# A change to a kernel

A Trainium2 kernel in raw Bass. Each change is traced through the code before it is run; then its result is given, and at the end why.

## The inputs

From the reference program:

~~~python
D_MODEL = 1024
BATCH = 1
SEQ = 4096
DEPTH = 1
N_MIXERS = 2
GRID_W = 64
N_FOURIER_GROUPS = 4
FOURIER_GROUP_DIM = D_MODEL // N_FOURIER_GROUPS
N_HEADS = 16
HEAD_DIM = D_MODEL // N_HEADS
WIN_ROWS = 8
WIN_COLS = 16
N_EXPERTS = 32
N_GROUPS = 4
EXPERTS_PER_GROUP = N_EXPERTS // N_GROUPS
TOP_K = 2
D_EXPERT = D_MODEL // 2
ROUTE_BLOCK = 256
DEEPNORM_ALPHA = (2 * DEPTH) ** 0.25
DEEPNORM_BETA = (8 * DEPTH) ** -0.25
LN_EPS = 1e-5
N_FOURIER_LAYERS = (DEPTH + N_MIXERS - 1) // N_MIXERS
N_NA_LAYERS = DEPTH // N_MIXERS
kernel_name = 'hybrid_fnet_natten_grouped_moe_deepnorm'
_drawn_inputs = setup_inputs
def setup_inputs(seed: int = 0) -> dict:
    key = jax.random.key(seed)
    ks = jax.random.split(key, 14)
    f32 = jnp.float32
    def nrm(k, shape, scale):
        return jax.random.normal(k, shape, f32) * scale
    d_inv = D_MODEL ** -0.5
    return {
        'x': nrm(ks[0], (BATCH, SEQ, D_MODEL), 1.0),
        'fourier_w_in': nrm(ks[1], (N_FOURIER_LAYERS, D_MODEL, D_MODEL), d_inv),
        'fourier_w_out': nrm(ks[2], (N_FOURIER_LAYERS, D_MODEL, D_MODEL), d_inv * DEEPNORM_BETA),
        'na_w_qkv': nrm(ks[3], (N_NA_LAYERS, D_MODEL, 3 * D_MODEL), d_inv),
        'na_rpb': nrm(ks[4], (N_NA_LAYERS, N_HEADS, 2 * WIN_ROWS - 1, 2 * WIN_COLS - 1), 0.02),
        'na_w_out': nrm(ks[5], (N_NA_LAYERS, D_MODEL, D_MODEL), d_inv * DEEPNORM_BETA),
        'router_w': nrm(ks[6], (D_MODEL, N_EXPERTS), d_inv),
        'router_b': nrm(ks[7], (N_EXPERTS,), 0.01),
        'expert_w_gate': nrm(ks[8], (DEPTH, N_EXPERTS, D_MODEL, D_EXPERT), d_inv),
        'expert_w_up': nrm(ks[9], (DEPTH, N_EXPERTS, D_MODEL, D_EXPERT), d_inv),
        'expert_w_down': nrm(ks[10], (DEPTH, N_EXPERTS, D_EXPERT, D_MODEL), D_EXPERT ** -0.5 * DEEPNORM_BETA),
        'ln_g': 1.0 + nrm(ks[11], (DEPTH, 2, D_MODEL), 0.02),
        'ln_b': nrm(ks[12], (DEPTH, 2, D_MODEL), 0.02),
    }
def setup_inputs(seed=0):
    import zlib
    import numpy as np
    out = dict(_drawn_inputs(seed))
    spreads = {}
    factors = {}
    for name, (base, spread) in spreads.items():
        noise = np.random.default_rng([zlib.crc32(name.encode()), seed]).standard_normal(out[name].shape)
        drawn = base * np.exp(spread * noise) if base else spread * noise
        out[name] = __import__('jax').numpy.asarray(drawn.astype(out[name].dtype))
    for name, factor in factors.items():
        out[name] = (out[name] * factor).astype(out[name].dtype)
    return out
~~~

## The kernel

This version passes the check below. Parts that the changes do not touch are left out, as marked.

~~~python
from contextlib import ExitStack
import numpy as np
import concourse.bass as bass
from concourse import mybir
P = 128
S, D = 4096, 1024
N2 = S // P
GROUP_DIM = 256
NG = D // GROUP_DIM
CH = D // P
HALF = 512
E, EG, EPG = 32, 4, 8
F = 512
FC = F // P
PAIRS = P // 2
GROUPS = PAIRS // 4
TILES = S // P
LANES = P // 2
UNIT, MIDDLE, NARROW = 320, 288, 256
LISTS = E + EG
CAP = 35 * P
FILL = 512
STARTS = -(-S // UNIT)
MAX_UNITS = 2 * S // UNIT + E
# ... lines 25 to 30 stand in the diff
ARENA = 16512
ALPHA = 2.0 ** 0.25
EPS = 1e-5
F32 = mybir.dt.float32
F32R = mybir.dt.float32r
I32 = mybir.dt.int32
ALU = mybir.AluOpType
ACT = mybir.ActivationFunctionType
AX = mybir.AxisListType.X
ds = bass.ds
def shape_constants():
    n1 = np.arange(P)[:, None]
    f1 = np.zeros((P, P))
    for p in range(PAIRS):
        f1[:, 2 * p] = np.cos(2 * np.pi * n1[:, 0] * p / P)
        f1[:, 2 * p + 1] = -np.sin(2 * np.pi * n1[:, 0] * p / P)
    f1[:, 1] = np.cos(np.pi * n1[:, 0])
    f1 /= np.sqrt(S * GROUP_DIM)
    def freqs(p):
        return np.arange(N2) * (P // 2) if p == 0 else p + P * np.arange(N2)
    m2 = np.zeros((P, PAIRS // 2, 2, 2, N2))
    n2 = np.arange(N2)[:, None]
    for p in range(PAIRS):
        th = 2 * np.pi * n2 * freqs(p)[None, :] / S
        c, s = np.cos(th), np.sin(th)
        q, j = p // 2, p % 2
        re, im = slice(j * 64, j * 64 + 32), slice(j * 64 + 32, j * 64 + 64)
        if p:
            m2[re, q, 0, j], m2[im, q, 0, j] = c, s
            m2[re, q, 1, j], m2[im, q, 1, j] = -s, c
        else:
            m2[re, q, 0, j, 0::2], m2[im, q, 0, j, 1::2] = c[:, 0::2], c[:, 1::2]
            m2[re, q, 1, j, 0::2], m2[im, q, 1, j, 1::2] = -s[:, 0::2], -s[:, 1::2]
            alt = (-1.0) ** n2[:, 0]
            m2[re, q, 0, j, 0] = (1 + alt) / 2
            m2[re, q, 1, j, 0] = (1 - alt) / 2
# ... lines 67 to 78 left out
    before = (np.arange(P)[:, None] < np.arange(P)[None, :]) * 1.0
# ... lines 80 to 88 left out
    at, cols, off = {}, [], 0
    for name, a in parts:
        a = a.reshape(P, -1)
        at[name] = (off, off + a.shape[1])
# ... lines 93 to 96 left out
def own_wait(eng, sem, value, gate):
    eng.wait_ge(sem, value)
    eng.sem_inc(gate, 1)
PASSES = ((0, 0), (0, 1), (1, 0))
class Steps:
    def __init__(self, eng, sem):
        self.eng, self.sem, self.start, self.k = eng, sem, 0, 0
    def begin(self, start):
        self.start, self.k = start, 0
# ... lines 106 to 129 left out
def trunk_kernel(nc, x, w_in, w_out, router_w, router_b, w_gate, w_up, w_down, ln_g, ln_b,
                 consts, const_at, m2, row_of, out):
    yd = nc.dram_tensor("first_stage", [P, N2, D], F32).ap()
    hd = nc.dram_tensor("h_rows", [S + FILL, D], F32).ap()
    lists = nc.dram_tensor("token_lists", [LISTS * CAP + P, 2], I32).ap()
    acc = nc.dram_tensor("sums", [S + FILL + P, D], F32).ap()
    with ExitStack() as ctx:
        def at(name, kib, cols, dt=F32):
            t = nc.alloc_sbuf_tensor_at(name, [P, cols], dt, offset=ARENA + int(kib * 1024))
            return t[:, :]
# ... lines 140 to 146 left out
        def sem(name):
            return ctx.enter_context(nc.semaphore(name))
        A = [at("a_hi", 0, CH * D, F32R), at("a_lo", 32, CH * D, F32R)]
        B = [at("b_hi", 64, CH * D, F32R), at("b_lo", 96, CH * D, F32R)]
        A, B = ([v.rearrange("p (c n) -> p c n", c=CH) for v in w] for w in (A, B))
        fold_t = at("fold", 0, CH * D)
        ych_t = at("ych", 32, 4 * D)
        xch_t = at("xch", 48, 4 * D)
        w_in_t = at("w_in_s", 64, CH * D)
        w_out_t = at("w_out_s", 96, CH * D)
        foldT_t = at("foldT", 128, CH * D)
        T_t = at("T", 160, CH * D)
        midT, T128 = at("midT", 192, D), at("T128", 196, D)
        xt_t = [at("xt_hi", 128, 2 * D, F32R), at("xt_lo", 136, 2 * D, F32R)]
        yt_t = at("yt", 144, 4 * D)
        rows_t = at("rows", 160, 4 * D)
        hT_t = at("hT", 176, 2 * D)
        lng, lnb = at("lng", 184, D), at("lnb", 188, D)
        edge = [at("edge_hi", 176, D, F32R), at("edge_lo", 180, D, F32R)]
        edge = [v.rearrange("p (c n) -> p c n", c=CH) for v in edge]
        cmp = at("cmp", 148, E * STARTS).rearrange("p (e j) -> p e j", e=E)
        upick, ucum, ubase = at("upick", 152, E), at("ucum", 188, E), at("ubase", 152.25, E)
        ucol = at("ucol", 152.5, 8)
        gt = [at(f"gt{i}", 188.25 + i / 32, EG) for i in range(7)]
        gti = at("gti", 188.5, EG, I32)
        lcol = at("lcol", 188.75, 4)
        lrow_f = [at(f"lrow_f{i}", 189 + i / 4, LANES)[0:1, :] for i in range(4)]
        grow = Row(192, 200)
        rw, m2s = grow.take("rw", CH * E), grow.take("m2s", 2 * 2 * P)
        def chunks(name, kib, n):
            return at(name, kib, n * F, F32R).rearrange("p (c f) -> p c f", c=n)
        wu = [chunks(f"wu_{n}", kib, CH) for n, kib in (("hi", 0), ("lo", 16))]
        wd = [at(f"wd_{n}", kib, FC * D, F32R).rearrange("p (c f) -> p c f", c=FC)
              for n, kib in (("hi", 32), ("lo", 48))]
        wg = [chunks(f"wg_{n}", kib, CH) for n, kib in (("hi", 64), ("lo", 80))]
        yrow = [at("yrow_a", 96, D), at("yrow_b", 100, D), at("yrow_c", 188, D)[0:LANES, :]]
        wraw = at("wraw", 104, SLOTS * D).rearrange("p (s d) -> p s d", s=SLOTS)
        mxT = [at(f"mxT_{n}", kib, CH * UNIT, F32R).rearrange("p (c n) -> p c n", c=CH)
               for n, kib in (("hi", 128), ("lo", 138))]
        sgate = at("sgate", 148, FC * UNIT).rearrange("p (c n) -> p c n", c=FC)
        hid = at("hid", 153, 2 * UNIT).rearrange("p (b n) -> p b n", b=2)
        hidT = at("hidT", 155.5, 2 * FC * UNIT, F32R).rearrange("p (h c n) -> p h c n", h=2, c=FC)
        ycross = at("ycross", 166, D)[0:LANES, :]
        hidC = at("hidC", 170, FC * P, F32R).rearrange("p (c n) -> p c n", c=FC)
# ... lines 191 to 196 stand in the diff
        rowix = keep.take("rowix", TILES, I32)
        base = keep.take("base", LISTS)
        utab = keep.take("utab", 5 * LANES + 3, I32)[0:1, :]
        ent_t = [keep.take(n, 6, I32) for n in ("ent_in", "ent_next", "ent_now")]
        rowg = keep.take("rowg", 4, I32)
        eps = keep.take("eps", 2)
        eps_c, eps2_c = eps[:, 0:1], eps[:, 1:2]
        rb = keep.take("rb", E)
        mid = keep.take("mid", CH * NG)
        lent3 = keep.take("lent3", 6, I32)
        lent_in_t, lent, pad_d = (lent3[:, 2 * i:2 * i + 2] for i in range(3))
        lents_t = keep.take("lents", 2 * FB, I32)
        pad_at = keep.byte / 1024
        padl = [keep.take(n, 2 * CAP // P, I32) for n in ("pad_e", "pad_g")]
        keep.take("ltab_end", 8)
        ltab = at("ltab", pad_at, LANES + LN_COLS + 2, I32)[0:1, :]
        def small(name, *dims):
            v = (keep if name.startswith("ln") else grow).take(name, int(np.prod(dims)))
            if len(dims) == 2:
                return v.rearrange("p (a b) -> p a b", a=dims[0])
            if len(dims) == 3:
                return v.rearrange("p (a b c) -> p a b c", a=dims[0], b=dims[1])
            return v
        lnst, lnmv = small("lnst", LB, 2, 6), small("lnmv", LB, 2)
        ln_cols = small("ln_cols", 3 * LB)
        lnstd, lnrs, lnsh = (ln_cols[:, LB * i:LB * i + LB] for i in range(3))
        desti = [grow.take(f"desti{b}", 6, I32) for b in range(2)]
        payg = [grow.take(f"payg{b}", 12, I32) for b in range(2)]
        scT = grow.take("scT", 2 * P)[0:E, :]
        sc, sel, sel2, eq = (small(n, 2, E) for n in ("sc", "sel", "sel2", "eq"))
        rank, msum = (small(n, 2, LISTS) for n in ("rank", "msum"))
        onehot = [small("onehot0", 2, E), small("onehot1", 2, E)]
        top = [small("top0", 2, EG), small("top1", 2, EG)]
        kmax, gsum, geq = (small(n, 2, EG) for n in ("kmax", "gsum", "geq"))
        gmax, gden = small("gmax", 2), small("gden", 2)
# ... lines 232 to 235 left out
        f1, ident, before, ones = (cview(n) for n in ("f1", "ident", "before", "ones"))
# ... lines 237 to 262 left out
        pairs = [ctx.enter_context(nc.psum_tensor(f"ps{i}", [P, D], F32)) for i in range(4)]
# ... lines 264 to 277 left out
        x_in = [sem("x_in0"), sem("x_in1")]
        y1_out = [sem("y1_out0"), sem("y1_out1")]
        job_ps, job_act, job_dve = sem("job_ps"), sem("job_act"), sem("job_dve")
        yt_in = [sem("yt_in0"), sem("yt_in1")]
        rows_in = [sem("rows_in0"), sem("rows_in1")]
        xj_ps, xj_ev = sem("xj_ps"), sem("xj_ev")
        q_ps, p_ps, q_ev, p_ev = (sem(n) for n in ("q_ps", "p_ps", "q_ev", "p_ev"))
        var_ok, std_ok, hg_ok, h_ok = (sem(n) for n in ("var_ok", "std_ok", "hg_ok", "h_ok"))
        h_out = [sem("h_out0"), sem("h_out1")]
        lg_ps, sg_ok, st_ps, m_ok, rk_ps, rk_ev, gate_ok, dest_ok = (
            sem(n) for n in ("lg_ps", "sg_ok", "st_ps", "m_ok", "rk_ps", "rk_ev", "gate_ok", "dest_ok"))
        list_out, glist_out = ([sem(f"{n}{b}") for b in range(2)] for n in ("list_out", "glist_out"))
        pad_made, pad_out = sem("pad_made"), sem("pad_out")
        ln_in, rowg_ok, payg_ok = (sem(n) for n in ("ln_in", "rowg_ok", "payg_ok"))
        dve_step = sem("dve_step")
        dve_gate, pool_gate, pe_gate = sem("dve_gate"), sem("pool_gate"), sem("pe_gate")
        edge_ok, edge_read, edge_zero = sem("edge_ok"), sem("edge_read"), sem("edge_zero")
        tab_ok = sem("tab_ok")
        utab_made, utab_ps = sem("utab_made"), sem("utab_ps")
        ab_ps, ab_hi, ab_lo, xl_ev = sem("ab_ps"), sem("ab_hi"), sem("ab_lo"), sem("xl_ev")
        wraw_in = [sem(f"wraw_in{n}") for n in range(SLOTS)]
        whi_ok, wlo_ok = sem("whi_ok"), sem("wlo_ok")
        sp_gate = sem("sp_gate")
        entries_in, entries_c_in, ent_ok, entc_ok = (
            sem(n) for n in ("entries_in", "entries_c_in", "ent_ok", "entc_ok"))
        xrow_in, xcrow_in, y_out, yc_out = (sem(n) for n in ("xrow_in", "xcrow_in", "y_out", "yc_out"))
        g_ps, u_ps, x_ps, xc_ps, xh_ev, xch_ev, xlo_ev, xclo_ev = (
            sem(n) for n in ("g_ps", "u_ps", "x_ps", "xc_ps", "xh_ev", "xch_ev", "xlo_ev", "xclo_ev"))
        silu_ok, hid_ok, hh_ev, hl_ev, hch_ev, hcl_ev = (
            sem(n) for n in ("silu_ok", "hid_ok", "hh_ev", "hl_ev", "hch_ev", "hcl_ev"))
        y0_ps, y1_ps, yc_ps, ya_ok, yd_ok, yx_ok, yc_ok = (
            sem(n) for n in ("y0_ps", "y1_ps", "yc_ps", "ya_ok", "yd_ok", "yx_ok", "yc_ok"))
        ln2_in = sem("ln2_in")
        lcol_made, ltab_ps, ltab_ok = (sem(n) for n in ("lcol_made", "ltab_ps", "ltab_ok"))
        lent_in, lrow_in, lrow_out = sem("lent_in"), sem("lrow_in"), sem("lrow_out")
        lent_ok, lvar_ok, lstd_ok, lgain_ok, lfin_ok = (
# ... lines 314 to 321 stand in the diff
        STEPS = N2 // 4
        B_JOBS, AB_JOBS = 2 * CH, 4 * CH
        def s1_bank(n):
            return (n + 4) % 6
        def s1_free(n):
            b = s1_bank(n)
            return JOB_S1 + n - 6 if n >= 6 else b + (32 if b < 4 else 24)
        def ab_bank(k):
            if k < B_JOBS:
                return 6 + k % 2
            a = (k - B_JOBS) % 8
            return a if a >= 6 else s1_bank(2 * N2 - 6 + a)
        def phase0_dst(j):
            h = slice(j % 2 * HALF, (j % 2 + 1) * HALF)
            if j < JOB_TR - 2:
                return T[:, j // 8, j % 8 // 2, h]
            if j < JOB_TR:
                return T128[0:NG, h]
            t = j - JOB_TR
            return foldT[:, t // 8, t % 8 // 2, h] if t < 16 else midT[0:NG, h]
        def ab_dst(j, part):
            return (B, A)[j // B_JOBS][part][:, j % B_JOBS // 2, j % 2 * HALF:(j % 2 + 1) * HALF]
        def s2_bank(jj):
            return psX[jj % 3]
        def turn_bank(jj):
            return psX[(jj + 4) % 3]
        def last_bank(jj):
            return psX[1 + jj % 2]
        def s2_src(jj):
            return s2_bank(jj).rearrange("p (c q m n) -> p c q m n", c=2, q=2, m=2)
        def s2_dst(part, m, jj):
            return xt[part][:, m, 2 * jj:2 * jj + 2, :].rearrange("p c (q n) -> p c q n", q=2)
        def piece(part, j):
            if j < GU_PIECES:
                w = (wg, wu)[j // 4][part]
                return w[:, 2 * (j % 4):2 * (j % 4) + 2, :].rearrange("p c f -> p (c f)")
# ... lines 358 to 364 left out
        def batches(eng):
            return eng.value_load(ltab[:, LANES + LN_COLS:LANES + LN_COLS + 1], min_val=1, max_val=-(-MAX_LN // FB))
# ... lines 367 to 383 left out
        def _(sp):
            for b in range(2):
                sp.sem_inc(y1_out[b], 16)
# ... lines 387 to 475 left out
            own_wait(sp, ent_ok, 1, sp_gate)
            load_entries(unit_row(sp, 1))
            sp.dma_start(lng2, bcast(ln_g[1], P)).then_inc(ln2_in, 16)
            sp.dma_start(lnb2, bcast(ln_b[1], P)).then_inc(ln2_in, 16)
            sp.wait_ge(ltab_ok, 1)
            for b in range(2):
                own_wait(sp, glist_out[b], 32 * (GROUPS // 2), sp_gate)
            def load_unit(u, more):
                e = unit_expert(sp, u)
                for j in range(PIECES):
                    load_piece(u, e, j)
                    if j == 0:
                        tile = ln_slot(u)
                        own_wait(sp, lent_ok, u, sp_gate)
                        load_ln_tile(tile)
                    if j == 3 and more:
                        row = unit_row(sp, u + 1)
                        own_wait(sp, ent_ok, u + 1, sp_gate)
# ... lines 494 to 499 left out
            with sp.Fori(0, batches(sp)) as i:
                own_wait(sp, batch_ok, i + 1, sp_gate)
                for b in range(FB):
                    start = ln_start(sp, first_tile + FB * i + b + 1)
                    sp.dma_start(lents[:, b, :], lists[ds(start, P), :]).then_inc(lents_in, 16)
            own_wait(sp, batch_ok, batches(sp) + 1, sp_gate)
        @block.tensor
        def _(pe):
# ... lines 508 to 608 left out
            def product_half(ps, m, w, h, edge_row=False):
                cols = slice(h * HALF, (h + 1) * HALF)
                if edge_row:
                    for n, (l, r) in enumerate(PASSES):
# ... lines 613 to 615 left out
                for n, (l, r) in enumerate(PASSES):
# ... lines 617 to 657 left out
            def turn_scores(g, dst=psS):
                own_wait(pe, sg_ok, g + 1, pe_gate)
# ... lines 660 to 712 left out
            for k, col in enumerate((0, 1, 2, 6)):
# ... lines 714 to 721 left out
            pe.sem_inc(y1_ps, 2)
            pe.sem_inc(yc_ps, 2)
# ... lines 724 to 738 left out
            def gate_or_up(ps, w, k, n):
                for i, (l, r) in enumerate(PASSES):
# ... lines 741 to 760 left out
            def down(u, t, h, done):
                cols = slice(h * HALF, (h + 1) * HALF)
                for i, (l, r) in enumerate(PASSES):
# ... lines 764 to 776 left out
            def unit(u, more):
# ... lines 778 to 804 left out
                if more:
                    pe.wait_ge(xlo_ev, 4 * u + 7)
                    next_wide = unit_wide(pe, u + 1)
                    with pe.If(next_wide > 0):
                        gathered = wides_to(pe, u + 1)
                        own_wait(pe, xcrow_in, 16 * gathered, pe_gate)
                        turn_xc()
                    with pe.Else():
                        pe.sem_inc(xc_ps, 1)
# ... lines 814 to 822 left out
                with pe.Else():
                    pe.sem_inc(yc_ps, 2)
# ... lines 825 to 837 left out
            with pe.Else():
                turn_first()
                pe.sem_inc(xc_ps, 1)
            all_units(pe, unit)
        @block.scalar
        def _(act):
# ... lines 844 to 882 left out
            def group(g, b, last=False):
# ... lines 884 to 889 left out
                nc.scalar.activation(lnstd[:, 0:2], lnmv[:, 0:2, 1], ACT.Sqrt, bias=eps_c).then_inc(std_ok, 1)
# ... lines 891 to 915 left out
            def take_xc(u):
# ... lines 917 to 919 left out
                with act.Else():
                    act.sem_inc(xch_ev, 1)
# ... lines 922 to 925 left out
            def ln_deviation(u):
                act.wait_ge(lvar_ok, u + 1)
                nc.scalar.activation(lnstd[:, 0:1], lnmv[:, 0, 1:2], ACT.Sqrt, bias=eps2_c).then_inc(lstd_ok, 1)
# ... lines 929 to 933 left out
            def unit(u, more):
# ... lines 935 to 945 left out
                    act.wait_ge(hid_ok, 4 * u + k + 1)
                    nc.scalar.copy(hidT[:, 0, k, :], hid[:, k % 2, :]).then_inc(hh_ev, 1)
                if more:
                    turn_x(u + 1, 0)
                    turn_x(u + 1, 1)
                act.wait_ge(hh_ev, 4 * u + 4)
                nc.scalar.copy(hidC[:, :, 0:LANES], hidT[:, 0, :, NARROW:UNIT].bitcast(F32)).then_inc(hch_ev, 1)
                if more:
                    split(u + 1, 4)
                y_half(u, 0)
                if more:
                    turn_x(u + 1, 2)
                    split(u + 1, 5)
                    turn_x(u + 1, 3)
                y_half(u, 1)
                if more:
                    take_xc(u + 1)
                    split(u + 1, 6)
                    split(u + 1, 7)
                with act.If(wide > 0):
                    y_cross(u, 0)
                    y_cross(u, 1)
                with act.Else():
                    act.sem_inc(yx_ok, 2)
            for j in range(4):
                split(0, j)
            empty_turn(tr_base(GROUPS), GROUPS - 1)
            scores(GROUPS - 1)
            act.wait_ge(p_ps, GROUPS)
            for j in range(4, SLOTS):
                split(0, j)
            act.wait_ge(tab_ok, 1)
            for k in range(4):
                turn_x(0, k)
            take_xc(0)
# ... lines 981 to 993 stand in the diff
            link = step.link
            nc.vector.memset(eps_c, EPS)
            nc.vector.memset(eps2_c, EPS / ALPHA ** 2)
            nc.vector.memset(base[:, :], 0.0)
            dve.wait_ge(pad_made, 3)
            nc.vector.tensor_scalar(padl[0], padl[0], FILL - 1, S, ALU.bitwise_and, ALU.bitwise_or
                                    ).then_inc(pad_made, 1)
            nc.vector.tensor_scalar(padl[1], padl[1], S - 1, 0, ALU.bitwise_and, ALU.bitwise_or
                                    ).then_inc(pad_made, 1)
            def fold_even():
                dve.wait_ge(wi_in, 16)
                nc.vector.tensor_tensor(foldq[:, 0, :, 1:P], w_in_g[:, :, 1:P],
                                        w_in_g[:, :, GROUP_DIM - 1:P:-1], ALU.add).then_inc(folded_e, 1)
                nc.vector.tensor_copy(foldq[:, 0, :, 0:1], w_in_g[:, :, 0:1]).then_inc(folded_e, 1)
                nc.vector.tensor_copy(midv.rearrange("p c g -> p (c g)").rearrange("p (q o) -> p q o", o=1),
                                      w_in_g[:, :, P:P + 1]).then_inc(folded_e, 1)
            def empty(dst, src, j):
                dve.wait_ge(job_ps, j + 1)
                nc.vector.tensor_copy(dst, src).then_inc(job_dve, 1)
            for j in range(1, JOB_S1, 2):
                if j == 11:
                    fold_even()
                dst = phase0_dst(j)
                empty(dst, bank[j % 8][0:dst.shape[0], :], j)
            def take_lo(k):
                dve.wait_ge(ab_hi, k + 1)
                nc.vector.tensor_tensor(ab_dst(k, 1), bank[ab_bank(k)], ab_dst(k, 0).bitcast(F32),
                                        ALU.subtract).then_inc(ab_lo, 1)
            for i in range(STEPS):
                for b in range(2):
                    dve.wait_ge(y1_out[b], 16 * i + 16)
                    for n in range(8 * i + 4 * b + 1, 8 * i + 4 * b + 4, 2):
                        empty(ych[:, b, n % 4 // 2, HALF:D], bank[s1_bank(n)], JOB_S1 + n)
                    take_lo(2 * i + b)
            for b in range(2):
# ... lines 1029 to 1034 left out
            def empty_s2(g):
                for jj in range(4):
                    dve.wait_ge(xj_ev, s2_base(g) + jj + 1)
                    for m in range(2):
                        a = nc.vector.tensor_tensor(s2_dst(1, m, jj), s2_src(jj)[:, :, :, m, :],
                                                    s2_dst(0, m, jj).bitcast(F32), ALU.subtract)
                    a.then_inc(xl_ev, 1)
            def statistics(src, s):
                nc.vector.bn_stats(lnst[:, s, 0, :], src[:, 0:HALF])
                link(nc.vector.bn_stats(lnst[:, s, 1, :], src[:, HALF:D]))
                dve.sem_inc(dve_gate, 1)
                return nc.vector.bn_aggr(lnmv[:, s, :], lnst[:, s].rearrange("p h w -> p (h w)"))
            def rows_cross(g, b, i):
                dve.wait_ge(q_ps, g + 1)
                dve.wait_ge(rows_in[b], 32 * i + 32)
                nc.vector.scalar_tensor_tensor(rows[:, b, 0, :], rows[:, b, 0, :], ALPHA,
                                               psQ[:, :], ALU.mult, ALU.add)
                nc.vector.scalar_tensor_tensor(rows[:, b, 1, :], rows[:, b, 1, :], ALPHA,
                                               psQ[:, :], ALU.mult, ALU.subtract).then_inc(q_ev, 1)
            def rows_ready(g, b):
# ... lines 1055 to 1060 left out
                for s in range(2):
                    a = statistics(rows[:, b, s, :], s)
                a.then_inc(var_ok, 1)
            def rows_finish(g, b):
                dve.wait_ge(var_ok, g + 1)
                for s in range(2):
                    nc.vector.scalar_tensor_tensor(rows[:, b, s, :], rows[:, b, s, :], lnmv[:, s, 0:1], lng[:, :],
                                                   ALU.subtract, ALU.mult).then_inc(hg_ok, 1)
                dve.wait_ge(std_ok, g + 1)
                link(nc.vector.reciprocal(lnrs[:, 0:2], lnstd[:, 0:2]))
                for s in range(2):
                    dve.wait_ge(hg_ok, 2 * g + s + 1)
                    nc.vector.scalar_tensor_tensor(rows[:, b, s, :], rows[:, b, s, :], lnrs[:, s:s + 1], lnb[:, :],
                                                   ALU.mult, ALU.add).then_inc(h_ok, 1)
# ... lines 1075 to 1078 left out
            def choose(g, src=psS):
# ... lines 1080 to 1083 left out
                for k in range(2):
                    link(nc.vector.tensor_reduce(top[k], grp(cur), AX, ALU.max))
                    link(nc.vector.tensor_tensor(grp(eq), grp(cur), rep_last(top[k], EPG), ALU.is_equal))
                    link(nc.vector.tensor_tensor(eq, eq, rep_mid(first, 2), ALU.mult))
# ... lines 1088 to 1090 left out
                    if k == 0:
                        link(nc.vector.scalar_tensor_tensor(
                            sel2.rearrange("p s e -> p (s e)"), onehot[0].rearrange("p s e -> p (s e)"),
                            -1e30, sel.rearrange("p s e -> p (s e)"), ALU.mult, ALU.add))
# ... lines 1095 to 1098 left out
                link(nc.vector.tensor_tensor(geq, geq, rep_mid(firstg, 2), ALU.mult))
# ... lines 1100 to 1102 left out
                for k in range(2):
                    link(nc.vector.tensor_tensor(grp(onehot[k]), grp(onehot[k]),
                                                 rep_last(msum[:, :, E:LISTS], EPG), ALU.mult))
# ... lines 1106 to 1115 left out
            def place(g, b, used):
                for k in range(2):
                    link(nc.vector.tensor_tensor(eq, sc, onehot[k], ALU.mult))
                    link(nc.vector.tensor_reduce(gk[:, :, k], eq, AX, ALU.add))
                link(nc.vector.tensor_tensor(gden, gk[:, :, 0], gk[:, :, 1], ALU.add))
                link(nc.vector.tensor_scalar(gden, gden, ALPHA, None, ALU.mult))
                link(nc.vector.reciprocal(gden, gden))
                dve.wait_ge(list_out[b], 64 * used)
                nc.vector.tensor_tensor(paygv[b][:, :, 0:2, 1].bitcast(F32), gk, rep_last(gden, 2),
                                        ALU.mult).then_inc(gate_ok, 1)
                for k in range(2):
                    link(nc.vector.tensor_tensor(eq, rank[:, :, 0:E], onehot[k], ALU.mult))
                    link(nc.vector.tensor_reduce(
                        destf[:, :, k], eq, AX, ALU.add))
                link(nc.vector.tensor_tensor(geq, rank[:, :, E:LISTS], msum[:, :, E:LISTS], ALU.mult))
# ... lines 1131 to 1135 left out
            def group(g, b, i):
                if not is_first(g, 2):
                    step.begin(2 * ROWS_STEPS + (ROUTE_STEPS + ROWS_STEPS) * (g - 2))
# ... lines 1139 to 1148 left out
                if not is_first(g, 2):
                    assert step.k == ROUTE_STEPS + ROWS_STEPS, step.k
# ... lines 1151 to 1166 left out
            def split(u, j):
                dve.wait_ge(whi_ok, PIECES * u + j + 1)
                nc.vector.tensor_tensor(piece(1, j), wraw[:, j % SLOTS, :], piece(0, j).bitcast(F32),
                                        ALU.subtract).then_inc(wlo_ok, 1)
            step.begin(2 * ROWS_STEPS + (ROUTE_STEPS + ROWS_STEPS) * (g - 2))
# ... lines 1172 to 1192 left out
            link(nc.vector.tensor_tensor(upick, upick, ucum, ALU.mult))
            nc.vector.tensor_scalar(ubase, expert_c[:, 0:E], ucol[:, 0:1], None, ALU.is_equal)
            link(nc.vector.tensor_reduce(ucol[:, 3:4], upick, AX, ALU.max))
            link(nc.vector.tensor_tensor(ubase, ubase, base[:, 0:E], ALU.mult))
            nc.vector.tensor_reduce(ucol[:, 4:5], ubase, AX, ALU.add)
            link(nc.vector.tensor_tensor(ucol[:, 3:4], unit_c, ucol[:, 3:4], ALU.subtract))
            nc.vector.tensor_scalar(ucol[:, 5:6], ucol[:, 0:1], float(CAP), None, ALU.mult)
            link(nc.vector.scalar_tensor_tensor(ucol[:, 4:5], ucol[:, 3:4], float(-UNIT), ucol[:, 4:5],
                                                ALU.mult, ALU.add))
            link(nc.vector.scalar_tensor_tensor(ucol[:, 1:2], ucol[:, 3:4], float(UNIT), ucol[:, 5:6],
                                                ALU.mult, ALU.add))
# ... lines 1204 to 1218 left out
            def turn_x(u, k):
                dve.wait_ge(xh_ev, 4 * u + k + 1)
                nc.vector.tensor_tensor(mxT[1][:, 2 * k:2 * k + 2, 0:NARROW],
                                        psT[k % 2].rearrange("p (c n) -> p c n", c=2),
                                        mxT[0][:, 2 * k:2 * k + 2, 0:NARROW].bitcast(F32),
                                        ALU.subtract).then_inc(xlo_ev, 1)
            def take_xc(u):
                wide = unit_wide(dve, u)
                with dve.If(wide > 0):
                    dve.wait_ge(xch_ev, u + 1)
                    nc.vector.tensor_tensor(mxT[1][:, :, NARROW:UNIT],
                                            psT[0].rearrange("p (c n) -> p c n", c=CH),
                                            mxT[0][:, :, NARROW:UNIT].bitcast(F32),
                                            ALU.subtract).then_inc(xclo_ev, 1)
                with dve.Else():
                    dve.sem_inc(xclo_ev, 1)
            def y_half(u, t):
                dve.wait_ge(y1_ps, 2 * u + t + 3)
                dve.wait_ge(entc_ok, u + 1)
                nc.vector.tensor_scalar(yrow[t][:, HALF:D], psY[1], gate_of(t), None,
                                        ALU.mult).then_inc(yd_ok, 1)
            def y_c(u, h):
                cols = slice(h * HALF, (h + 1) * HALF)
                dve.wait_ge(yx_ok, 2 * u + h + 1)
                nc.vector.scalar_tensor_tensor(yrow[2][:, cols], psY[h][0:LANES, :], gate_of(2, LANES),
                                               ycross[:, cols], ALU.mult, ALU.add).then_inc(yc_ok, 1)
            tiles, past, upto, off, lim, pick, ends = gt
            def ln_tiles():
# ... lines 1247 to 1253 left out
                link(nc.vector.tensor_tensor(ends, ends, tiles, ALU.mult))
                link(nc.vector.tensor_tensor(past, upto, tiles, ALU.subtract))
                nc.vector.tensor_reduce(lcol[:, 0:1], ends, AX, ALU.add)
                nc.vector.tensor_scalar(lcol[:, 2:3], unit_c, upto[:, EG - 1:EG], -1.0, ALU.min, ALU.add)
                link(nc.vector.scalar_tensor_tensor(off, past, float(-P), ebase[:, E:LISTS], ALU.mult, ALU.add))
                link(nc.vector.tensor_scalar(lcol[:, 3:4], lcol[:, 2:3], float(P), None, ALU.mult))
# ... lines 1260 to 1262 left out
                link(nc.vector.scalar_tensor_tensor(pick, upto, lcol[:, 2:3], pick, ALU.is_gt, ALU.mult))
                link(nc.vector.tensor_tensor(pick, pick, off, ALU.mult))
                nc.vector.tensor_reduce(lcol[:, 1:2], pick, AX, ALU.add).then_inc(lcol_made, 1)
            def ln_table():
# ... lines 1267 to 1275 left out
                link(nc.vector.scalar_tensor_tensor(last_u, expert_c[0:1, :], more_f[:, 0:1], done,
                                                    ALU.is_equal, ALU.mult))
                link(nc.vector.tensor_reduce(more_f[:, 1:2], last_u, AX, ALU.add))
                link(nc.vector.tensor_tensor(more_f[:, 2:3], more_f[:, 3:4], more_f[:, 1:2], ALU.subtract))
                link(nc.vector.tensor_scalar(more_f[:, 2:3], more_f[:, 2:3], float(UNIT // FB), None, ALU.mult))
# ... lines 1281 to 1284 left out
                link(nc.vector.scalar_tensor_tensor(more_f[:, 5:6], more_f[:, 4:5], float(-FB), more_f[:, 3:4],
                                                    ALU.mult, ALU.add))
                nc.vector.tensor_scalar(ltab[:, LANES + LN_COLS + 1:LANES + LN_COLS + 2], more_f[:, 5:6], 0.0,
                                        None, ALU.max).then_inc(ltab_ok, 1)
            LN_STEPS = 2
            def ln_statistics(u):
                dve.wait_ge(lrow_in, 16 * u + 16)
                step.begin(unit_steps + LN_STEPS * u)
                statistics(lnrow, 0).then_inc(lvar_ok, 1)
            def ln_gain(u):
                dve.wait_ge(lvar_ok, u + 1)
                nc.vector.scalar_tensor_tensor(lnrow, lnrow, lnmv[:, 0, 0:1], lng2, ALU.subtract, ALU.mult
                                               ).then_inc(lgain_ok, 1)
                dve.wait_ge(lstd_ok, u + 1)
                link(nc.vector.reciprocal(lnrs[:, 0:1], lnstd[:, 0:1]))
            def ln_shift(u):
                dve.wait_ge(lgain_ok, u + 1)
                nc.vector.scalar_tensor_tensor(lnrow, lnrow, lnrs[:, 0:1], lnb2, ALU.mult, ALU.add
                                               ).then_inc(lfin_ok, 1)
            def unit(u, more):
# ... lines 1305 to 1312 left out
                for k in range(FC):
# ... lines 1314 to 1317 left out
                    nc.vector.tensor_tensor(hid[:, k % 2, :], sgate[:, k, :], psU[k % 2][:, 0:UNIT],
                                            ALU.mult).then_inc(hid_ok, 1)
                    dve.wait_ge(hh_ev, 4 * u + k + 1)
                    nc.vector.tensor_tensor(hidT[:, 1, k, :], hid[:, k % 2, :],
                                            hidT[:, 0, k, :].bitcast(F32), ALU.subtract).then_inc(hl_ev, 1)
                if more:
                    turn_x(u + 1, 0)
                    turn_x(u + 1, 1)
                dve.wait_ge(hl_ev, 4 * u + 4)
                nc.vector.tensor_copy(hidC[:, :, LANES:P], hidT[:, 1, :, NARROW:UNIT].bitcast(F32)
                                      ).then_inc(hcl_ev, 1)
                if more:
                    split(u + 1, 3)
                    turn_x(u + 1, 2)
                    split(u + 1, 4)
                y_half(u, 0)
                if more:
                    split(u + 1, 5)
                    turn_x(u + 1, 3)
                    take_xc(u + 1)
                    split(u + 1, 6)
                y_half(u, 1)
                if more:
                    split(u + 1, 7)
                with dve.If(wide > 0):
                    y_c(u, 0)
                    y_c(u, 1)
                with dve.Else():
                    dve.sem_inc(yc_ok, 2)
            for j in range(2, SLOTS):
                split(0, j)
            ln_tiles()
            for k in range(4):
                turn_x(0, k)
            take_xc(0)
            for j in range(SLOTS, GU_PIECES):
                split(0, j)
            ln_table()
            dve.sem_inc(yd_ok, 2)
            dve.sem_inc(yc_ok, 2)
            dve.wait_ge(ln2_in, 32)
# ... lines 1359 to 1386 stand in the diff
                nc.gpsimd.iota(pad.rearrange("p (r w) -> p r w", w=2), [[1, CAP // P], [0, 2]], base=0,
                               channel_multiplier=CAP // P).then_inc(pad_made, 1)
            nc.gpsimd.iota(pad_d, [[-(S + FILL), 2]], base=S + FILL, channel_multiplier=1).then_inc(pad_made, 1)
            pool.wait_ge(wi_in, 16)
            nc.gpsimd.memset(foldq[:, 1, :, 0:1], 0.0).then_inc(folded_o, 1)
            nc.gpsimd.tensor_tensor(foldq[:, 1, :, 1:P], w_in_g[:, :, 1:P],
                                    w_in_g[:, :, GROUP_DIM - 1:P:-1], ALU.subtract).then_inc(folded_o, 1)
            def fetch(g, i, b):
                if not is_first(g, 2):
                    pool.wait_ge(xj_ps, tr_base(g - 1) + 4)
                    pool.wait_ge(h_out[b], 64 * i)
                nc.gpsimd.tensor_copy(rowg[:, 2 * b:2 * b + 2], rowix[:, ds(2 * g, 2)]
                                      ).then_inc(rowg_ok, 1)
                own_wait(pool, rowg_ok, g + 1, pool_gate)
                for s in range(2):
                    pool.indirect_dma_start(
                        rows[:, b, s, :], None, x,
                        bass.IndirectOffsetOnAxis(ap=rowg[:, 2 * b + s:2 * b + s + 1], axis=0)
                    ).then_inc(rows_in[b], 16)
            def list_tokens(g, b, used):
                pool.wait_ge(list_out[b], 64 * used)
                own_wait(pool, glist_out[b], 32 * used, pool_gate)
                nc.gpsimd.tensor_copy(paygv[b][:, :, 0:2, 0], rep_last(rowix[:, ds(2 * g, 2)], 2)
                                      ).then_inc(payg_ok, 1)
                nc.gpsimd.tensor_copy(paygv[b][:, :, 2, :], rep_last(rowix[:, ds(2 * g, 2)], 2)
                                      ).then_inc(payg_ok, 1)
                pool.wait_ge(payg_ok, 2 * g + 2)
                pool.wait_ge(gate_ok, g + 1)
                own_wait(pool, dest_ok, g + 1, pool_gate)
                for k in range(3):
                    for s in range(2):
                        j = 3 * s + k
                        pool.indirect_dma_start(
                            lists, bass.IndirectOffsetOnAxis(ap=desti[b][:, j:j + 1], axis=0),
                            payg[b][:, 2 * j:2 * j + 2], None).then_inc((list_out if k < 2 else glist_out)[b], 16)
            def store_h(g, b):
                own_wait(pool, h_ok, 2 * g + 2, pool_gate)
# ... lines 1424 to 1455 left out
            def gather(u):
                own_wait(pool, entries_in, 16 * u + 16, pool_gate)
# ... lines 1458 to 1461 left out
            def gather_c(u):
                wide = unit_wide(pool, u)
                with pool.If(wide > 0):
                    own_wait(pool, entries_c_in, 32 * u + 32, pool_gate)
# ... lines 1466 to 1468 left out
            def gathered(u):
                wide = unit_wide(pool, u)
                with pool.If(wide > 0):
                    own_wait(pool, xcrow_in, 16 * wides_to(pool, u), pool_gate)
                own_wait(pool, entries_c_in, 32 * u + 32, pool_gate)
                own_wait(pool, xrow_in, 32 * u + 32, pool_gate)
# ... lines 1475 to 1477 left out
            def turned(u):
                pool.wait_ge(x_ps, 4 * u + 4)
                own_wait(pool, xc_ps, u + 1, pool_gate)
            def ln_gather(u):
                if not is_first(u):
                    own_wait(pool, lrow_out, 16 * u, pool_gate)
                own_wait(pool, lent_in, 16 * u + 16, pool_gate)
                nc.gpsimd.tensor_copy(lent, lent_in_t).then_inc(lent_ok, 1)
                own_wait(pool, lent_ok, u + 1, pool_gate)
                pool.indirect_dma_start(lnrow, None, acc, bass.IndirectOffsetOnAxis(ap=lent[:, 0:1], axis=0)
                                        ).then_inc(lrow_in, 16)
            def ln_store(u):
                own_wait(pool, lfin_ok, u + 1, pool_gate)
                pool.indirect_dma_start(out, bass.IndirectOffsetOnAxis(ap=lent[:, 1:2], axis=0), lnrow, None
                                        ).then_inc(lrow_out, 16)
            def unit(u, ahead):
                wide = unit_wide(pool, u)
                for t in range(2):
                    pool.wait_ge(ya_ok, 2 * u + t + 3)
                    own_wait(pool, yd_ok, 2 * u + t + 3, pool_gate)
# ... lines 1498 to 1502 left out
                with pool.If(wide > 0):
                    own_wait(pool, yc_ok, 2 * u + 4, pool_gate)
                    scatter(2, LANES, yc_out)
                    own_wait(pool, yc_out, 16 * wides_to(pool, u), pool_gate)
                own_wait(pool, y_out, 32 * u + 32, pool_gate)
                if ahead:
                    nc.gpsimd.tensor_copy(ent_now, ent_next).then_inc(entc_ok, 1)
                    own_wait(pool, entc_ok, u + 2, pool_gate)
                    ln_store(u + 1)
                if ahead == 2:
                    gathered(u + 2)
                    nc.gpsimd.tensor_copy(ent_next, ent_in).then_inc(ent_ok, 1)
                    own_wait(pool, ent_ok, u + 3, pool_gate)
                    ln_gather(u + 2)
            ln_gather(0)
            gather(0)
            pool.wait_ge(tab_ok, 1)
            gather_c(0)
            gathered(0)
            nc.gpsimd.tensor_copy(ent_now, ent_in).then_inc(ent_ok, 1)
            own_wait(pool, ent_ok, 1, entc_ok)
            pool.sem_inc(ya_ok, 2)
            turned(0)
            gather(1)
            gather_c(1)
            gathered(1)
            nc.gpsimd.tensor_copy(ent_next, ent_in).then_inc(ent_ok, 1)
            own_wait(pool, ent_ok, 2, pool_gate)
            pool.sem_inc(batch_ok, 1)
            ln_store(0)
            ln_gather(1)
            second_last = before_last(pool)
            with pool.Fori(0, second_last) as u:
                unit(u, 2)
            unit(second_last, 1)
            unit(second_last + 1, 0)
# ... lines 1539 to 1555 stand in the diff
    import concourse.bacc as bacc
    from concourse.bass_utils import run_bass_kernel_spmd
    nc = bacc.Bacc("TRN2", target_bir_lowering=False, num_devices=1)
    arrays, ap = {}, {}
    def declare(name, a):
        arrays[name] = a
        ap[name] = nc.dram_tensor(name, a.shape, mybir.dt.from_np(a.dtype), kind="ExternalInput").ap()
    for name in _INS:
        declare(name, np.ascontiguousarray(inputs[name]))
    packed, const_at, m2, row_of = shape_constants()
    declare("consts", packed)
    declare("second_stage", m2)
    declare("row_of", row_of)
    out = nc.dram_tensor("out", (1, S, D), F32, kind="ExternalOutput").ap()
    trunk_kernel(nc, ap["x"][0], ap["fourier_w_in"][0], ap["fourier_w_out"][0], ap["router_w"],
                 ap["router_b"], ap["expert_w_gate"][0], ap["expert_w_up"][0],
                 ap["expert_w_down"][0], ap["ln_g"][0], ap["ln_b"][0],
                 ap["consts"], const_at, ap["second_stage"], ap["row_of"], out[0])
    r = run_bass_kernel_spmd(nc, [arrays], core_ids=[0])
    return r.results[0]["out"]
~~~

## The check

Each version is built for the chip and then run in the instruction-level simulator with its race detector on. The run must end, and the outputs must be finite and agree with the reference within bounds. A version can fail by a data race, a semaphore race, a deadlock, NaN or inf, wrong values, a read of memory that it has not written, or a refusal by the build. The simulator fills memory that was never written with NaN and refuses most reads of bytes that still belong to an earlier tile.

## Change 1, to the kernel above

~~~diff
--- before.py
+++ after.py
@@ -25,6 +25,8 @@
 SLOTS = 6
 PIECES, GU_PIECES = 12, 8
 FB = 10
+STORE_LAG = 4
+FB_ORDER = [*range(1, FB, 2), *range(0, FB, 2)]
 MAX_LN = TILES + EG - 1
 LN_COLS = 80
 LB = 4
@@ -191,6 +193,9 @@
         xrow = [at("xrow_a", 176, D), at("xrow_b", 180, D), at("xrow_c", 184, D)[0:LANES, :]]
         lnrow = at("lnrow", 172, D)
         fin_r = at("fin_r", 0, FB * D).rearrange("p (b d) -> p b d", b=FB)
+        fin_j = [at(f"fin_j{k}", 4 * FB + 4 * k, D) for k in range(2)]
+        fin_neg, fin_var, fin_std, fin_rs = (
+            at(n, 4 * FB + 8 + k, FB) for k, n in enumerate(("fin_neg", "fin_var", "fin_std", "fin_rs")))
         lng2, lnb2 = at("lng2", 192, D), at("lnb2", 196, D)
         keep = Row(200, 207.8)
         cst = keep.take("cst", consts.shape[1])
@@ -314,8 +319,9 @@
             sem(n) for n in ("lent_ok", "lvar_ok", "lstd_ok", "lgain_ok", "lfin_ok"))
         lents_in, batch_ok = sem("lents_in"), sem("batch_ok")
         fin_in = [sem(f"fin_in{b}") for b in range(FB)]
-        fstd_ok, fn_ok, fr_ok, fg_ok, fh_ok, fin_out = (
-            sem(n) for n in ("fstd_ok", "fn_ok", "fr_ok", "fg_ok", "fh_ok", "fin_out"))
+        fin_out = [sem(f"fin_out{b}") for b in range(FB)]
+        fmean_ok, fvar_ok, fstd_ok, fr_ok, fg_ok, fh_ok = (
+            sem(n) for n in ("fmean_ok", "fvar_ok", "fstd_ok", "fr_ok", "fg_ok", "fh_ok"))
         JOB_TR = 18
         JOB_S1 = JOB_TR + 18
         JOB_END = JOB_S1 + 2 * N2
@@ -981,13 +987,26 @@
             for j in range(SLOTS, GU_PIECES):
                 split(0, j)
             all_units(act, unit)
+            def mean(t, i, b):
+                act.wait_ge(fin_in[b], 16 * i + 16)
+                nc.scalar.activation(fin_j[0], fin_r[:, b, :], ACT.Identity, scale=-1.0 / D,
+                                     accum_out=fin_neg[:, b:b + 1]).then_inc(fmean_ok, 1)
+            def variance(t, b):
+                act.wait_ge(fmean_ok, t + 1)
+                nc.scalar.activation(fin_j[1], fin_r[:, b, :], ACT.Square, bias=fin_neg[:, b:b + 1],
+                                     accum_out=fin_var[:, b:b + 1]).then_inc(fvar_ok, 1)
             def deviation(t, b):
-                act.wait_ge(fn_ok, t + 1)
-                nc.scalar.activation(lnstd[:, b % LB:b % LB + 1], lnmv[:, b % LB, 1:2], ACT.Sqrt,
-                                     bias=eps2_c).then_inc(fstd_ok, 1)
+                act.wait_ge(fvar_ok, t + 1)
+                nc.scalar.activation(fin_std[:, b:b + 1], fin_var[:, b:b + 1], ACT.Sqrt,
+                                     scale=1.0 / D, bias=eps2_c).then_inc(fstd_ok, 1)
             with act.Fori(0, batches(act)) as i:
-                for b in range(FB):
-                    deviation(FB * i + b, b)
+                for k in range(FB + 1):
+                    if k < FB:
+                        mean(FB * i + k, i, FB_ORDER[k])
+                    if k:
+                        deviation(FB * i + k - 1, FB_ORDER[k - 1])
+                    if k < FB:
+                        variance(FB * i + k, FB_ORDER[k])
         @block.vector
         def _(dve):
             step = Steps(dve, dve_step)
@@ -1359,28 +1378,20 @@
             unit_steps = step.start + step.k
             all_units(dve, unit)
             units = dve.value_load(utab[:, 4 * LANES:4 * LANES + 1], min_val=E, max_val=MAX_UNITS)
-            def normal(t, i, b):
-                dve.wait_ge(fin_in[b], 16 * i + 16)
-                step.begin(unit_steps + LN_STEPS * units + t)
-                statistics(fin_r[:, b, :], b % LB).then_inc(fn_ok, 1)
             def gain(t, b):
-                dve.wait_ge(fn_ok, t + 1)
-                nc.vector.scalar_tensor_tensor(fin_r[:, b, :], fin_r[:, b, :], lnmv[:, b % LB, 0:1], lng2,
-                                               ALU.subtract, ALU.mult).then_inc(fg_ok, 1)
                 dve.wait_ge(fstd_ok, t + 1)
-                nc.vector.reciprocal(lnrs[:, b % LB:b % LB + 1], lnstd[:, b % LB:b % LB + 1]).then_inc(fr_ok, 1)
+                nc.vector.scalar_tensor_tensor(fin_r[:, b, :], fin_r[:, b, :], fin_neg[:, b:b + 1], lng2,
+                                               ALU.add, ALU.mult).then_inc(fg_ok, 1)
+                nc.vector.reciprocal(fin_rs[:, b:b + 1], fin_std[:, b:b + 1]).then_inc(fr_ok, 1)
             def shift(t, b):
                 dve.wait_ge(fr_ok, t + 1)
                 dve.wait_ge(fg_ok, t + 1)
-                nc.vector.scalar_tensor_tensor(fin_r[:, b, :], fin_r[:, b, :], lnrs[:, b % LB:b % LB + 1], lnb2,
+                nc.vector.scalar_tensor_tensor(fin_r[:, b, :], fin_r[:, b, :], fin_rs[:, b:b + 1], lnb2,
                                                ALU.mult, ALU.add).then_inc(fh_ok, 1)
             with dve.Fori(0, batches(dve)) as i:
-                for b in range(FB + 1):
-                    if b < FB:
-                        normal(FB * i + b, i, b)
-                    if b:
-                        gain(FB * i + b - 1, b - 1)
-                        shift(FB * i + b - 1, b - 1)
+                for k, b in enumerate(FB_ORDER):
+                    gain(FB * i + k, b)
+                    shift(FB * i + k, b)
         @block.gpsimd
         def _(pool):
             for pad in padl:
@@ -1539,17 +1550,19 @@
             own_wait(pool, lrow_out, 16 * second_last + 32, pool_gate)
             with pool.Fori(0, batches(pool)) as i:
                 own_wait(pool, lents_in, 16 * FB * i + 16 * FB, pool_gate)
-                for b in range(FB):
+                for b in FB_ORDER:
                     pool.indirect_dma_start(fin_r[:, b, :], None, acc,
                                             bass.IndirectOffsetOnAxis(ap=lents[:, b, 0:1], axis=0)
                                             ).then_inc(fin_in[b], 16)
-                for b in range(FB):
-                    if b:
-                        own_wait(pool, fin_out, 16 * FB * i + 16 * b, pool_gate)
-                    own_wait(pool, fh_ok, FB * i + b + 1, pool_gate)
+                for k, b in enumerate(FB_ORDER):
+                    if k >= STORE_LAG:
+                        own_wait(pool, fin_out[FB_ORDER[k - STORE_LAG]], 16 * i + 16, pool_gate)
+                    own_wait(pool, fh_ok, FB * i + k + 1, pool_gate)
                     pool.indirect_dma_start(out, bass.IndirectOffsetOnAxis(ap=lents[:, b, 0:1], axis=0),
-                                            fin_r[:, b, :], None).then_inc(fin_out, 16)
-                own_wait(pool, fin_out, 16 * FB * i + 16 * FB, batch_ok)
+                                            fin_r[:, b, :], None).then_inc(fin_out[b], 16)
+                for b in FB_ORDER[FB - STORE_LAG:]:
+                    own_wait(pool, fin_out[b], 16 * i + 16, pool_gate)
+                pool.sem_inc(batch_ok, 1)
 _INS = ["x", "fourier_w_in", "fourier_w_out", "router_w", "router_b",
         "expert_w_gate", "expert_w_up", "expert_w_down", "ln_g", "ln_b"]
 def kernel(**inputs):
~~~

### Trace

1. The diff, in order.
 - Constants: `STORE_LAG = 4`; `FB_ORDER` = 1,3,5,7,9,0,2,4,6,8.
 - SBUF: `fin_j` at 40 and 44 KiB; `fin_neg`, `fin_var`, `fin_std`, `fin_rs` at 48, 49, 50, 51 KiB.
 - Semaphores: `fin_out` becomes ten; `fn_ok` goes; `fmean_ok` and `fvar_ok` come.
 - ScalarE: `mean` and `variance` are new, `deviation` is rewired, and the loop is pipelined over k = 0..10.
 - VectorE: `normal` goes; `gain` and `shift` use the new columns.
 - Pool: gathers and stores follow `FB_ORDER`, stores lag by four, and `batch_ok` gets a separate increment.

2. Space. `fin_r` is 10 x 4 KiB, bytes 0 to 40 KiB. `fin_j[0]` fills 40 to 44, `fin_j[1]` 44 to 48. Each column tensor is 40 bytes at a KiB boundary, so none touches its neighbour. `wd_hi` (32 to 48) and `wd_lo` (48 to 64) lie under them. Can ScalarE write there while TensorE still reads the last unit's down weights? `mean` waits for `fin_in[b]`, whose gather Pool issues only after the last `unit`. That unit waits for `ya_ok`, `yd_ok` and, when wide, `yc_ok`, which are raised by evacuations that follow the down products. The weight reads are therefore finished, and so are the weight writes that they consumed.

3. Semaphore total. The change adds nine for `fin_out` and a net one for the statistics. The printed semaphores come to roughly 120, of the 256 on the core, of which some are reserved.

4. ScalarE, first trips (i = 0).
 - k=0: `mean(0)` on b=1 waits `fin_in[1]` >= 16, writes `fin_j[0]` and `fin_neg[1]`; `variance(0)` waits `fmean_ok` >= 1.
 - k=1: `mean(1)` on b=3; `deviation(0)` waits `fvar_ok` >= 1; `variance(1)` waits `fmean_ok` >= 2.
 - k=5: b=0; `deviation(4)` on b=9 waits `fvar_ok` >= 5.
 - k=10: only `deviation(9)` on b=8, waiting `fvar_ok` >= 10.
 Does `mean(k+1)` overwrite `fin_j[0]` while `mean(k)` still writes? `variance(k)` has already waited for `fmean_ok` >= k+1, and it precedes `mean(k+1)`. Does `variance(k+1)` meet `variance(k)` on `fin_j[1]`? `deviation(k)` waits for `fvar_ok` >= k+1 just before it. Both scratch reuses are closed, as are the same-engine reads of `fin_neg` and `fin_var`.

5. Arithmetic. The accumulator output is the sum of -x/D, so `fin_neg` is minus the mean. `Square` with that bias sums (x-mean)^2. `Sqrt` with scale 1/D and `eps2_c` gives sqrt(var + EPS/ALPHA^2), the former quantity. The ScalarE page defines the input as scale*in + bias and says that the accumulator adds fp32 results along the free dimension. `gain` uses `ALU.add` with minus the mean, which matches the old subtraction. All operands are fp32 SBUF, with [P,1] bias columns. Each column has its writer: `mean` for `fin_neg`, `variance` for `fin_var`, `deviation` for `fin_std`, and the reciprocal for `fin_rs`.

6. VectorE. `gain(t)` waits `fstd_ok` >= t+1. That deviation waited for the variance, which waited for the mean, so both ScalarE reads of `fin_r[:, b]` are over before the in-place write. `shift(t)` waits `fr_ok` and `fg_ok` >= t+1, covering the two same-engine results that the VectorE page says need a semaphore. t = FB*i + k on both engines with the same `FB_ORDER`, so counts and slots agree: t=5 is b=0, t=9 is b=8, and t=10 is b=1 of the second batch. The removed `step.begin` only served the chained statistics. No later Steps use is printed, and `lnmv` has no reader left in this phase.

7. Column reuse across batches. `mean(10)` waits `fin_in[1]` >= 32, whose gather comes after Pool waited for all ten `fh_ok` of batch 0. Every reader of `fin_neg` and `fin_std` precedes those through `fg_ok` and `fr_ok`, and the reader of `fin_rs` is the `shift` that raises `fh_ok`.

8. Pool waits. For i=0: k=0..3 store b=1,3,5,7 after `fh_ok` 1..4. k=4 waits `fin_out[1]` >= 16, then stores b=9. k=5 waits `fin_out[3]`; k=9 waits `fin_out[0]` (order position 5). The tail loop waits b=2,4,6,8. All ten are waited for once per batch, each at 16*i+16, and every semaphore has a single DMA in flight. The DMA page's warning about two in-flight DMAs sharing one semaphore is thus met. `pool.sem_inc(batch_ok, 1)` follows the last wait, so SP rewrites `lents` and the next gathers rewrite `fin_r` only after every store has read them. `batch_ok` rises once per batch as before.

9. Deadlock? ScalarE needs only gathers, VectorE needs ScalarE, and Pool stores need VectorE in the same order. Each batch's gathers are all issued before its first store wait. No cycle exists.

10. Removed ordering. Formerly each store waited for the previous one; now up to four run together. Can two write the same row of `out`? Real tokens appear once over the four group lists. `padl[1]`, however, is ANDed with `S - 1`, so a list's tail entries name real rows equal to their list position. A tail tile that reaches such entries can share rows with the tile that owns those tokens, or with another group's tail. With eight tiles in the last group, the last tail is b=9 at position 4 and the previous tail is b=1 at position 0; position 4 waits for position 0, so those are ordered. b=6 and b=8, at positions 8 and 9, are also ordered after b=9. b=3,5,7,0,2,4 can be in flight beside it. Whether a pad row lies in one of these depends on the drawn routing, on `row_of` and on which tiles the final batch holds, and those lines are left out. Any doubled row carries the same finished value, since every `acc` sum is complete here, so the numbers cannot go wrong.

11. Can repeats come from clamping? `ltab` holds max(tiles - FB*batches, 0) as the first tile, so the batches end exactly on the last tile unless there are fewer tiles than the batches cover. With at least 32 tiles that needs an unusually large batch count. The left-out lines decide, and nothing printed points to it.

12. Weighing. Statistics, scratch reuse, counts and the batch hand-over are all closed. The riskiest new access is the group of four concurrent scatters to `out`, if they hold pad rows; `own_wait(pool, fin_out[FB_ORDER[k - STORE_LAG]], ...)` orders only some pairs. A write-write race there is possible but not shown for these inputs, and the values would agree. The forecast is a pass, with a data race as the main alternative.

Verdict before the run: it passes the check (chance of passing: 66 in 100).

### Result

The version passed the check. It also gave the right result on a Trainium2 chip.

## Why change 1 passed

A near version failed with a data race:

~~~text
RaceCondition: Single-core race (core 0)
WRITE(ln_cols_138) without proper synchronization with prior op READ(ln_cols_138) which is DVE instruction #2297, but this WRITE is only synchronized with DVE instructions through #2295.
Prior Instruction I-6762 : DVE Reciprocal out=[dt.float32@ln_cols_138_set+5:[[12, 128], [1, 1]]] in=[dt.float32@ln_cols_138_set+1:[[12, 128], [1, 1]]]  update:S[fr_ok]++1
[cut]
~~~

From that version to this one:

~~~diff
--- before.py
+++ after.py
@@ -195,5 +195,6 @@
         fin_r = at("fin_r", 0, FB * D).rearrange("p (b d) -> p b d", b=FB)
         fin_j = [at(f"fin_j{k}", 4 * FB + 4 * k, D) for k in range(2)]
-        fin_neg, fin_var = at("fin_neg", 4 * FB + 8, FB), at("fin_var", 4 * FB + 9, FB)
+        fin_neg, fin_var, fin_std, fin_rs = (
+            at(n, 4 * FB + 8 + k, FB) for k, n in enumerate(("fin_neg", "fin_var", "fin_std", "fin_rs")))
         lng2, lnb2 = at("lng2", 192, D), at("lnb2", 196, D)
         keep = Row(200, 207.8)
@@ -997,5 +998,5 @@
             def deviation(t, b):
                 act.wait_ge(fvar_ok, t + 1)
-                nc.scalar.activation(lnstd[:, b % LB:b % LB + 1], fin_var[:, b:b + 1], ACT.Sqrt,
+                nc.scalar.activation(fin_std[:, b:b + 1], fin_var[:, b:b + 1], ACT.Sqrt,
                                      scale=1.0 / D, bias=eps2_c).then_inc(fstd_ok, 1)
             with act.Fori(0, batches(act)) as i:
@@ -1382,9 +1383,9 @@
                 nc.vector.scalar_tensor_tensor(fin_r[:, b, :], fin_r[:, b, :], fin_neg[:, b:b + 1], lng2,
                                                ALU.add, ALU.mult).then_inc(fg_ok, 1)
-                nc.vector.reciprocal(lnrs[:, b % LB:b % LB + 1], lnstd[:, b % LB:b % LB + 1]).then_inc(fr_ok, 1)
+                nc.vector.reciprocal(fin_rs[:, b:b + 1], fin_std[:, b:b + 1]).then_inc(fr_ok, 1)
             def shift(t, b):
                 dve.wait_ge(fr_ok, t + 1)
                 dve.wait_ge(fg_ok, t + 1)
-                nc.vector.scalar_tensor_tensor(fin_r[:, b, :], fin_r[:, b, :], lnrs[:, b % LB:b % LB + 1], lnb2,
+                nc.vector.scalar_tensor_tensor(fin_r[:, b, :], fin_r[:, b, :], fin_rs[:, b:b + 1], lnb2,
                                                ALU.mult, ALU.add).then_inc(fh_ok, 1)
             with dve.Fori(0, batches(dve)) as i:
~~~

The weakest place is the deviation column that ScalarE writes and VectorE reads. `deviation` waits only for `fvar_ok`, which ScalarE itself raises, so within a batch nothing makes ScalarE wait for VectorE. The allocation of `fin_std` and `fin_rs` with `FB` columns keeps this right: all ten b values differ, so no column is rewritten within a batch. Across batches, `mean` waits for `fin_in[b]` >= 16*i + 16. Pool issues that gather only after all ten `fh_ok` counts, and `shift` waits for `fr_ok` before raising `fh_ok`.

The near version used `lnstd[:, b % LB:b % LB + 1]` with `LB = 4`. `FB_ORDER` gives columns 1,3,1,3,1,0,2,0,2,0, so reuse comes after two tiles. The message names a Reciprocal reading `ln_cols_138_set+1` and writing `+5`: `lnstd` and `lnrs` column 1. The unnamed writer is likely a later `deviation` on b=5 or b=9. It is synchronized only through DVE #2295, while the read is #2297.

The original kernel also used `b % LB`, but its `deviation` waited for `fn_ok`, raised by VectorE after earlier reciprocals had been waited for. The rule, from the code and the message: a write needs a wait covering the previous read on the other engine.

The trace in hindsight. The forecast was right. Step 7 decided it, closing reuse of `fin_neg`, `fin_std` and `fin_rs` across batches; step 4's loop shows each column written once per batch. The trace never remarked that separate columns are what replaces the lost `fn_ok` wait, and step 12 ranked the scatters as riskiest.

Step 3 is loose: "The printed semaphores come to roughly 120" fits the kernel before the change, whose printed names give 122. With the ten that the change adds they give 132, with some lines left out.

Steps 10 and 11 rested on left-out lines. Step 11's "unusually large batch count" was a guess: `batches` is capped at 4, and 4 batches cover 40 tiles. The pass shows no reported race among concurrent scatters for these inputs. Other routing was not run.

To carry over. When a change moves a producer's statistics to another engine, so that its wait on the consumer disappears, check each small result column: count the distance to its next write in the actual tile order, and find the wait that covers the consumer's last read.
